# A change to a kernel

A Trainium2 kernel in Tile for eight cores. Each change is traced through the code before it is run; then its result is given, and at the end why.

## The inputs

From the reference program:

~~~python
D_MODEL = 2048
BATCH = 1
SEQ = 512
DEPTH = 1
HEAD_DIM = 64
N_HEADS_TOTAL = D_MODEL // HEAD_DIM
N_HEADS_A = N_HEADS_TOTAL // 4
N_KV_A = N_HEADS_A // 4
N_HEADS_B = N_HEADS_TOTAL // 4
N_HEADS_C = N_HEADS_TOTAL // 2
BLOCK = 128
WINDOW_A = 128
DILATED_PAIRS = ((128, 1), (512, 4), (2048, 16))
N_BUCKETS = 32
T5_MAX_DIST = 2048
D_FF = 256 * (-(-(8 * D_MODEL // 3) // 256))
CONV_WIDTH = 3
EPS = 1e-6
NEG_INF = -1e30
A_Q = N_HEADS_A * HEAD_DIM
A_KV = N_KV_A * HEAD_DIM
B_W = N_HEADS_B * HEAD_DIM
C_W = N_HEADS_C * HEAD_DIM
IN_WIDTH = A_Q + 2 * A_KV + 3 * B_W + 3 * C_W
MIX_WIDTH = A_Q + B_W + C_W
kernel_name = "hymba_style_swa_stickbreak_dilated_convffn"
_drawn_inputs = setup_float32
def setup_float32(seed: int = 0) -> dict:
    key = jax.random.key(0)
    ks = jax.random.split(key, 20)
    f32 = jnp.float32
    def nrm(k, shape, scale):
        return jax.random.normal(k, shape, f32) * scale
    return {
        "x": nrm(ks[0], (BATCH, SEQ, D_MODEL), 1.0),
        "attn_norm": 1.0 + nrm(ks[1], (DEPTH, D_MODEL), 0.02),
        "w_in": nrm(ks[2], (DEPTH, D_MODEL, IN_WIDTH), D_MODEL ** -0.5),
        "a_q_gain": 1.0 + nrm(ks[3], (DEPTH, HEAD_DIM), 0.02),
        "a_k_gain": 1.0 + nrm(ks[4], (DEPTH, HEAD_DIM), 0.02),
        "a_sinks": nrm(ks[5], (DEPTH, N_HEADS_A), 0.5),
        "c_q_gain": 1.0 + nrm(ks[6], (DEPTH, HEAD_DIM), 0.02),
        "c_k_gain": 1.0 + nrm(ks[7], (DEPTH, HEAD_DIM), 0.02),
        "rel_bias_table": nrm(ks[8], (N_BUCKETS, N_HEADS_A + N_HEADS_C), 0.5),
        "mix_out_gain": 1.0 + nrm(ks[9], (DEPTH, MIX_WIDTH), 0.02),
        "w_out": nrm(ks[10], (DEPTH, MIX_WIDTH, D_MODEL), MIX_WIDTH ** -0.5),
        "ffn_norm": 1.0 + nrm(ks[11], (DEPTH, D_MODEL), 0.02),
        "w_up": nrm(ks[12], (DEPTH, D_MODEL, 2 * D_FF), D_MODEL ** -0.5),
        "conv_w": nrm(ks[13], (DEPTH, CONV_WIDTH, 2 * D_FF), CONV_WIDTH ** -0.5),
        "conv_b": nrm(ks[14], (DEPTH, 2 * D_FF), 0.02),
        "w_down": nrm(ks[15], (DEPTH, D_FF, D_MODEL), D_FF ** -0.5),
    }
def setup_float32(seed=0):
    import zlib
    import numpy as np
    out = dict(_drawn_inputs(seed))
    spreads = {}
    factors = {'a_q_gain': 6.564,
     'a_k_gain': 8.0,
     'a_sinks': 57.318,
     'c_q_gain': 5.033,
     'c_k_gain': 5.436,
     'mix_out_gain': 3.636,
     'ffn_norm': 5.068,
     'conv_b': 5.098}
    for name, (base, spread) in spreads.items():
        noise = np.random.default_rng([zlib.crc32(name.encode()), seed]).standard_normal(out[name].shape)
        drawn = base * np.exp(spread * noise) if base else spread * noise
        out[name] = __import__('jax').numpy.asarray(drawn.astype(out[name].dtype))
    for name, factor in factors.items():
        out[name] = (out[name] * factor).astype(out[name].dtype)
    return out
def setup_inputs():
    return {k: jnp.asarray(v).astype(jnp.bfloat16) for k, v in setup_float32(0).items()}
~~~

## The kernel

This version passes the check below. Parts that the changes do not touch are left out, as marked.

~~~python
import math
import numpy as np
import ml_dtypes
import concourse.bass as bass
import concourse.tile as tile
from concourse import mybir
F32, BF, HF = mybir.dt.float32, mybir.dt.bfloat16, mybir.dt.float16
ACT = mybir.ActivationFunctionType
OP = mybir.AluOpType
GROUP = [list(range(8))]
EIGHT = ("core_a", "core_b", "hbm")
EPS = 1e-6
def input_shard_spec():
    return {
        "w_out": (None, None, EIGHT),
        "w_down": (None, None, EIGHT),
        "a_sinks": (None, EIGHT),
        "ffn_norm": (None, EIGHT),
    }
def _bucket(d):
    d = np.maximum(d, 0)
    large = 16 + (np.log(np.maximum(d, 1).astype(np.float32) / np.float32(16)) / np.float32(math.log(128.0))
                  * np.float32(16)).astype(np.int32)
    return np.where(d < 16, d, np.minimum(large, 31))
# ... lines 25 to 48 left out
def kernel(tc, ins, outs):
# ... lines 50 to 57 left out
    with ExitStack() as top, ExitStack() as whole:
        pool = lambda **kw: top.enter_context(tc.tile_pool(**kw))
        cons = pool(name="cons", bufs=1)
        psum = top.enter_context(tc.psum_pool(name="psum", bufs=1))
        work = pool(name="work", bufs=3)
        def bank(tag, bufs):
            def get(shape, dt=F32):
                return psum.tile(shape, dt, name="p" + tag, tag=tag, bufs=bufs)
            return get
        pa, pb, pc = bank("a", 2), bank("b", 3), bank("c", 3)
        E = mybir.EngineType
        manual = lambda: tc.manual_schedule(engines={E.PE, E.Activation, E.DVE, E.Pool})
        def behind(ins, first, cls=mybir.DependencyClass.Sync):
            tc.add_manual_dep(ins.ins, first.ins.name, mybir.DependencyInfo(cls, mybir.DependencyReason.DATA),
                              reason="order")
        long = pool(name="long", bufs=1)
        attp = tc.tile_pool(name="att", bufs=1, side="right")
        att = attp.__enter__()
        p1 = tc.tile_pool(name="p1", bufs=1)
# ... lines 77 to 79 left out
        def load(**kw):
            paced.append(nc.sync.dma_start(**kw))
            if len(paced) > 3:
                behind(paced[-1], paced[-4])
            return paced[-1]
        z0 = long.tile([128, 12288], BF, name="z0", tag="z")
        xn = [z0[:, t * 2048:(t + 1) * 2048] for t in range(4)]
        an = cons.tile([16, 128], BF, name="an")
        c16 = cons.tile([128, 768], HF, name="c16")
        cbf = cons.tile([128, 384], BF, name="cbf")
        oh = cons.tile([32, 640], BF, name="oh")
        lm = cons.tile([3, 640], F32, name="lm")
        const = lambda tl, a, nm: nc.sync.dma_start(out=tl, in_=nc.inline_tensor(a, nm)[:, :])
        const(cbf[:, 0:128], cbn[:, 0:128].copy(), "cbt")
        nc.sync.dma_start(out=an[:], in_=ins["attn_norm"][0].rearrange("(k p) -> k p", p=128))
# ... lines 95 to 98 left out
        def load_in(name, *segs, step=16):
            w = p1c.tile([128, 16, sum(n for _, n in segs)], BF, name=name)
            dst = 0
            for src, n in segs:
                for k in range(0, 16, step):
                    load(out=w[:, k:k + step, dst:dst + n], in_=wv[:, k:k + step, bass.ds(src, n)])
                dst += n
            return w
        const(oh[:], ohn, "oht")
        const(lm[:], lmn, "lmt")
        w_cq = load_in("w_cq", (2304 + pid * 128, 128), step=8)
        const(cbf[:, 128:384], cbn[:, 128:384].copy(), "cbu")
        const(c16[:], c16n, "c16t")
        w_ck = load_in("w_ck", (3328 + pid * 128, 128), step=8)
        w_abq = load_in("w_abq", (pid * 64, 64), (768 + pid * 64, 64))
        w_abk = load_in("w_abk", (512 + kv * 64, 64), (1280 + pid * 64, 64))
        w_v = load_in("w_v", (4352 + pid * 128, 128), (640 + kv * 64, 64), (1792 + pid * 64, 64))
        wo = att.tile([128, 16, 256], BF, name="wo")
        w_out = ins["w_out"][0]
# ... lines 118 to 120 left out
        xres = att.tile([128, 4, 256], BF, name="xres")
        load(out=xres[:], in_=x[:, bass.ds(pid * 256, 256)].rearrange("(t p) c -> p t c", p=128))
        wuv = w_up.rearrange("(k p) c -> p k c", p=128)
        def load_up(w, dst, src, n, step=4):
            return [load(out=w[:, k:k + step, dst:dst + n], in_=wuv[:, k:k + step, bass.ds(src + pid * 704, n)])
                    for k in range(0, 16, step)]
        wu1 = long.tile([128, 16, 640], BF, name="wu1")
        load_up(wu1, 0, 0, 384)
        load_up(wu1, 384, 5632, 256)
        wu2 = long.tile([128, 16, 768], BF, name="wu2", tag="z")
        load_up(wu2, 0, 384, 320)
        ident, tri, ones, strict, big, flip = (c16[:, i * 128:(i + 1) * 128] for i in range(6))
        tab = cons.tile([32, 3], BF, name="tab")
        sm = cons.tile([36, 128], BF, name="sm")
        sink = cons.tile([128, 1], BF, name="sink")
        sinkf = cons.tile([128, 1], F32, name="sinkf")
        cv = cons.tile([8, 768], BF, name="cv")
        c32 = cons.tile([128, 256], F32, name="c32")
        identb, blk, ind = cbf[:, 0:128], cbf[:, 128:256], cbf[:, 256:384]
        ident32, ones32 = c32[:, 0:128], c32[:, 128:256]
        epsc = cons.tile([128, 1], F32, name="epsc")
        mhalf = cons.tile([128, 12], F32, name="mhalf")
        gan = cons.tile([128, 16], BF, name="gan")
        strip = att.tile([128, 3, 512], F32, name="strip")
        vec = cons.tile([3, 640], F32, name="vec")
        vecd = dram.tile([3, 640], F32, name="vecd")
        col = cons.tile([128, 36], F32, name="col")
        qg = cons.tile([128, 2], F32, name="qg")
        colv = cons.tile([128, 6, 8], F32, name="colv")
        mixv = cons.tile([128, 4], F32, name="mixv")
        xT = p1c.tile([128, 16, 512], BF, name="xT")
        kC = att.tile([128, 512], HF, name="kC")
        qC = [att.tile([128, 512], HF, name=f"qC{h}") for h in range(2)]
        kAB = att.tile([128, 512], HF, name="kAB")
        qA = att.tile([128, 512], HF, name="qA")
        qB = att.tile([128, 512], HF, name="qB")
        nqB = att.tile([128, 512], HF, name="nqB")
        v = att.tile([128, 4, 2, 256], HF, name="v")
        gCt = [att.tile([128, 8, 130], F32, name=f"gC{h}") for h in range(2)]
        gC = [g[:].bitcast(BF) for g in gCt]
        gABt = [att.tile([128, 8, 132], F32, name=f"gAB{h}") for h in range(2)]
        gAB = [g[:].bitcast(BF) for g in gABt]
        payCt = [att.tile([128, 130], F32, name=f"payC{h}") for h in range(2)]
        payABt = [att.tile([128, 132], F32, name=f"payAB{h}") for h in range(2)]
        sq2 = [att.tile([128, 256], BF, name=f"sq2{h}") for h in range(4)]
        payXt = [long.tile([128, 129], F32, name=f"payX{t}") for t in range(4)]
        gXt = [long.tile([128, 2, 8, 129], F32, name=f"gX{h}") for h in range(2)]
        gX = [g[:].bitcast(BF) for g in gXt]
        x1 = long.tile([128, 4, 256], F32, name="x1")
        spare = gXt[1][:].rearrange("p a b c -> p (a b c)")
        junk = spare[:, 0:1024].bitcast(BF)
        sp = [[att.tile([128, 256], HF, name=f"sp{h}{j}") for j in range(4)] for h in range(2)]
        aB = [[att.tile([128, 256], HF, name=f"aB{h}{j}") for j in range(4)] for h in range(2)]
        with manual():
            nc.scalar.preload_act_table_set("natural_log_exp_and_others")
            nc.vector.memset(sm[:], 0.0)
            nc.vector.memset(epsc[:], EPS)
            nc.vector.memset(mhalf[:], -0.5)
            rb_t = ins["rel_bias_table"]
            with nc.allow_non_contiguous_dma("three columns"):
                nc.gpsimd.dma_start(out=tab[:, 0:1], in_=rb_t[:, bass.ds(pidg, 1)])
                nc.gpsimd.dma_start(out=tab[:, 1:3], in_=rb_t[:, bass.ds(8 + pidg * 2, 2)])
            for row, nm in ((32, "c_q_gain"), (33, "c_k_gain"), (34, "a_q_gain"), (35, "a_k_gain")):
                nc.gpsimd.dma_start(out=sm[row:row + 1, 0:64], in_=ins[nm][0:1, :])
            nc.gpsimd.dma_start(out=sm[0:2, :], in_=ins["ffn_norm"][0].rearrange("(k p) -> k p", p=128))
            mg = ins["mix_out_gain"]
            nc.gpsimd.dma_start(out=sm[2:3, :], in_=mg[0:1, bass.ds(1024 + pidg * 128, 128)])
            for h in range(2):
                nc.gpsimd.dma_start(out=sm[3:4, 64 * h:64 * h + 64], in_=mg[0:1, bass.ds(512 * h + pidg * 64, 64)])
            nc.gpsimd.dma_start(out=sink[:], in_=ins["a_sinks"][0:1, 0:1].broadcast_to([128, 1]))
            nc.gpsimd.memset(qC[0][64:128], 0.0)
            nc.gpsimd.memset(qC[1][0:64], 0.0)
# ... lines 193 to 199 left out
            def keep_warm(n, a):
                for i in range(n):
                    nc.tensor.matmul(warm[:], lhsT=a[:, 0:128], rhs=a[:, 0:512], start=True, stop=True)
            keep_warm(8, zero)
            ssq = cons.tile([128, 4, 3], F32, name="ssq")
            def square(t, act, i, a, b):
                if act:
                    nc.scalar.activation(junk[:, a:b], xn[t][:, a:b], ACT.Square, accum_out=ssq[:, t, i:i + 1])
                else:
                    nc.vector.tensor_tensor_reduce(junk[:, a:b], xn[t][:, a:b], xn[t][:, a:b], 1.0, 0.0,
                                                   OP.mult, OP.add, ssq[:, t, i:i + 1])
            def turn_x(t, k0, act):
                ps = (pc if act else pa)([128, 8, 128], BF)
                for k in range(8):
                    nc.tensor.transpose(ps[:, k, :], xn[t][:, (k0 + k) * 128:(k0 + k + 1) * 128], identb)
                dst = xT[:, k0:k0 + 8, t * 128:(t + 1) * 128]
                if act:
                    nc.scalar.activation(dst, ps[:], ACT.Copy)
                else:
                    nc.vector.tensor_copy(dst, ps[:])
            def gain(e, w, k0, k1, a=0, b=128):
                e.tensor_tensor(w[:, k0:k1, a:b].bitcast(HF), w[:, k0:k1, a:b],
                                gan[:, k0:k1].unsqueeze(2).broadcast_to([128, k1 - k0, b - a]), OP.mult)
            for t in range(4):
                turn_x(t, 0, False)
                turn_x(t, 8, True)
                if t == 0:
                    ps = pb([128, 16], BF)
                    nc.tensor.transpose(ps[:], an[:], identb[0:16, 0:16])
                    nc.vector.tensor_copy(gan[:], ps[:])
                keep_warm(2 if t < 3 else 7, xn[0])
                if t < 3:
                    square(t, True, 0, 0, 512)
                    square(t, False, 1, 512, 768)
            one2 = cons.tile([2, 128], BF, name="one2")
            nc.vector.memset(one2[:], 1.0)
# ... lines 236 to 238 left out
            nc.vector.memset(ssq[:, 3, 1:2], 0.0)
            gain(nc.vector, w_cq, 0, 8)
            gain(nc.vector, w_cq, 8, 16)
            for a, b in ((0, 512), (512, 640)):
                ps = pb([3, b - a])
# ... lines 244 to 246 left out
            nc.gpsimd.dma_start(out=vecd[:], in_=vec[:])
            square(3, False, 2, 0, 768)
            gain(nc.vector, w_ck, 0, 8)
            gain(nc.vector, w_ck, 8, 16)
            val = cons.tile([128, 4, 2], F32, name="val")
            vhl = cons.tile([128, 4, 2, 2], BF, name="vhl")
            rows2 = spare[0:2, 1536:2048].bitcast(BF).rearrange("p (a b) -> p a b", a=2)
            rbc = spare[:, 1024:1536]
            def row_norms():
                m = work.tile([128, 4], F32, name="m", tag="w0", bufs=12)
                nc.vector.tensor_reduce(m[:], ssq[:], mybir.AxisListType.X, OP.add)
                nc.vector.tensor_scalar(m[:], m[:], 1.0 / 2048, EPS, OP.mult, OP.add)
                nc.vector.tensor_scalar(val[:, :, 0], m[:], EPS, None, OP.mult)
                ln = work.tile([128, 4], F32, name="ln", tag="w0", bufs=12)
                nc.scalar.activation(ln[:], m[:], ACT.Ln)
                nc.scalar.activation(val[:, :, 1], ln[:], ACT.Exp, scale=-0.5)
                nc.vector.tensor_copy(vhl[:, :, :, 0], val[:])
                nc.vector.tensor_tensor(vhl[:, :, :, 1], val[:], vhl[:, :, :, 0], OP.subtract)
            def row_turn():
                for i in range(2):
                    ps = pb([2, 512])
                    for t in range(4):
                        nc.tensor.matmul(ps[:, t * 128:(t + 1) * 128], lhsT=vhl[:, t, i, :], rhs=identb, start=True, stop=True)
                    nc.scalar.activation(rows2[:, i, :], ps[:], ACT.Copy)
            def row_spread():
                ps = pb([128, 512])
                nc.tensor.matmul(ps[:], lhsT=one2[:], rhs=rows2[:, 1, :], start=True, stop=True)
                nc.scalar.activation(rbc, ps[:], ACT.Copy)
# ... lines 275 to 280 left out
            class Proj:
                def __init__(self, w, lo, n, bank=pa):
                    self.w, self.k, self.n, self.ts = w, 0, n, slice(lo, lo + n)
                    self.ps = bank([128, n])
                def run(self, n):
                    for k in range(self.k, self.k + n):
                        nc.tensor.matmul(self.ps[:], lhsT=self.w[:, k, :].bitcast(HF), rhs=xT[:, k, self.ts], start=(k == 0), stop=(k == 15))
                    self.k += n
                def square(self, rows):
                    self.sq = work.tile([128, 512], BF, name="sq", tag="w1", bufs=8)
                    nc.scalar.activation(self.sq[0:rows, 0:self.n], self.ps[0:rows], ACT.Square)
                def norm(self, dst, gain, rows, rev):
                    n = self.n
                    ms = pc([128, n])
                    nc.tensor.matmul(ms[0:rows], lhsT=blk[0:rows, 0:rows], rhs=self.sq[0:rows, 0:n], start=True, stop=False)
                    nc.tensor.matmul(ms[0:rows], lhsT=one2[:, 0:rows], rhs=rows2[:, 0, self.ts], start=False, stop=True)
                    rs = work.tile([128, 512], F32, name="rs", tag="w2", bufs=5)
                    nc.scalar.activation(rs[0:rows, 0:n], ms[0:rows], ACT.Ln)
                    nc.scalar.activation(rs[0:rows, 0:n], rs[0:rows, 0:n], ACT.Exp, scale=-0.5)
                    for d, a, b in dst:
                        f = (lambda t: t.rearrange("p (i q) -> p i q", q=128)) if rev else (lambda t: t)
                        o = f(d[:, self.ts])[:, :, ::-1] if rev else d[:, self.ts]
                        nc.vector.scalar_tensor_tensor(o, f(self.ps[a:b]), gain[a:b], f(rs[a:b, 0:n]), OP.mult, OP.mult)
            class Soft:
                def __init__(self, q, k, strip_h, i, lo, sinks):
                    self.n = n = (i + 1 - lo) * 128
                    self.lo, self.i, self.sinks = lo, i, sinks
                    self.strip_h = strip_h
                    s = self.s = pb([128, n])
                    nc.tensor.matmul(s[:], lhsT=q[:, i * 128:(i + 1) * 128], rhs=k[:, lo * 128:(i + 1) * 128],
                                     start=True, stop=True)
                def exps(self):
                    n, s, sinks, strip_h = self.n, self.s, self.sinks, self.strip_h
                    neg = work.tile([128, 512], F32, name="neg", tag="w2", bufs=5)
                    st = self.st = work.tile([128, 4], F32, name="st", tag="w0", bufs=12)
                    nc.vector.tensor_tensor_reduce(neg[:, 0:n], s[:], strip_h[:, 512 - n:512], 1.0, -3e38, OP.add, OP.max, st[:, 0:1])
                    if sinks:
                        nc.vector.tensor_scalar(st[:, 1:2], st[:, 0:1], sinkf[:], -1.0, OP.max, OP.mult)
                    else:
                        nc.vector.tensor_scalar(st[:, 1:2], st[:, 0:1], -1.0, None, OP.mult)
                    p = self.p = work.tile([128, 512], HF, name="p", tag="w3", bufs=4)
                    nc.scalar.activation(p[:, 0:n], neg[:, 0:n], ACT.Exp, bias=st[:, 1:2], accum_out=st[:, 2:3])
                    if sinks:
                        nc.scalar.activation(st[:, 3:4], sinkf[:], ACT.Exp, bias=st[:, 1:2])
                def scale(self):
                    st = self.st
                    if self.sinks:
                        nc.vector.tensor_tensor(st[:, 2:3], st[:, 2:3], st[:, 3:4], OP.add)
                    ri = work.tile([128, 1], F32, name="ri", tag="w0", bufs=12)
                    nc.vector.reciprocal(ri[:], st[:, 2:3])
                    fr = self.fr = work.tile([128, 128], HF, name="fr", tag="w1", bufs=8)
                    nc.vector.tensor_scalar(fr[:], flip, ri[:], None, OP.mult)
                def turn(self):
                    p, n, fr = self.p, self.n, self.fr
                    self.ps = pc([128, n])
                    for j in range(n // 128):
                        nc.tensor.matmul(self.ps[:, j * 128:(j + 1) * 128], lhsT=p[:, j * 128:(j + 1) * 128], rhs=fr[:],
                                         start=True, stop=True)
                def keep(self, act):
                    self.pt = att.tile([128, self.n], HF, name="pt", tag=f"pt{self.n}", bufs=4)
                    if act:
                        nc.scalar.activation(self.pt[:], self.ps[:], ACT.Copy)
                    else:
                        nc.vector.tensor_copy(self.pt[:], self.ps[:])
            class Values:
                def __init__(self, t):
                    self.t = t
                    self.ps = pa([128, 2, 2, 64])
                    for k in range(16):
                        nc.tensor.matmul(self.ps[:].rearrange("p a b c -> p (a b c)"), lhsT=xT[:, k, t * 128:(t + 1) * 128],
                                         rhs=w_v[:, k, :].bitcast(HF), start=(k == 0), stop=(k == 15))
                def keep(self):
                    r = val[:, self.t, 1:2]
                    nc.vector.tensor_scalar(v[:, self.t, :, 0:64], self.ps[:, :, 0, :], r, None, OP.mult)
                    nc.scalar.activation(v[:, self.t, :, 192:256], self.ps[:, :, 1, :], ACT.Copy, scale=r)
            def span(hh, j):
                return max(hh * 256, j * 128), hh * 256 + 256
            def stick_z(hh, j):
                a, b = span(hh, j)
                z = pc([128, b - a])
                nc.tensor.matmul(z[:], lhsT=kAB[:, j * 128:(j + 1) * 128], rhs=qB[:, a:b], start=True, stop=True)
                return z
            def stick_l(hh, j, z):
                a, b = span(hh, j)
                az = work.tile([128, 512], F32, name="az", tag="w2", bufs=5)
                nc.scalar.activation(az[:, 0:b - a], z[:], ACT.Abs)
                nc.scalar.activation(az[:, 0:b - a], az[:, 0:b - a], ACT.Exp, scale=-1.0)
                nc.scalar.activation(az[:, 0:b - a], az[:, 0:b - a], ACT.Ln, bias=1.0)
                return az
            def stick_sp(hh, j, z, az):
                a, b = span(hh, j)
                o = a - hh * 256
                nc.vector.scalar_tensor_tensor(sp[hh][j][:, o:256], z[:], 0.0, az[:, 0:b - a], OP.max, OP.add)
                if j >= 2 * hh:
                    nc.vector.tensor_tensor(sp[hh][j][:, o:o + 128], sp[hh][j][:, o:o + 128], strict, OP.mult)
            def stick_e(hh, j):
                a, b = span(hh, j)
                o = a - hh * 256
                e = pb([128, 256])
                nc.tensor.matmul(e[:, o:256], lhsT=kAB[:, j * 128:(j + 1) * 128], rhs=nqB[:, a:b], start=True, stop=False)
                if j >= 2 * hh:
                    nc.tensor.matmul(e[:, o:o + 128], lhsT=ident, rhs=big, start=False, stop=False)
                for jj in range(j + 1, 2 * hh + 2):
                    oo = span(hh, jj)[0] - hh * 256
                    nc.tensor.matmul(e[:, oo:256], lhsT=ones, rhs=sp[hh][jj][:, oo:256], start=False, stop=False)
                nc.tensor.matmul(e[:, o:256], lhsT=tri, rhs=sp[hh][j][:, o:256], start=False, stop=True)
                nc.scalar.activation(aB[hh][j][:, o:256], e[:, o:256], ACT.Exp, scale=-1.0)
            cq = Proj(w_cq, 0, 512)
            gain(nc.gpsimd, w_abk, 0, 16)
            gain(nc.gpsimd, w_v, 0, 16)
            nc.gpsimd.dma_start(out=cv[0:6, 0:704],
                                in_=ins["conv_w"][0].rearrange("i (h c) -> (i h) c", h=2)[:, bass.ds(pidg * 704, 704)])
            nc.gpsimd.dma_start(out=cv[6:8, 0:704],
                                in_=ins["conv_b"].rearrange("o (h c) -> (o h) c", h=2)[:, bass.ds(pidg * 704, 704)])
            nc.gpsimd.tensor_copy(cv[:, 704:768], cv[:, 640:704])
            cq.run(16)
            row_norms()
            cq.square(128)
            ck = Proj(w_ck, 0, 512)
            gain(nc.vector, w_abq, 0, 8)
            gain(nc.vector, w_abq, 8, 16)
            ck.run(6)
            row_turn()
            ck.run(6)
            ps = pb([128, 36], BF)
            nc.tensor.transpose(ps[:], sm[:], identb[0:36, 0:36])
# ... lines 407 to 409 left out
            cq.norm([(qC[0][0:64], 0, 64), (qC[1][64:128], 64, 128)], qg[:, 0:1], 128, True)
            ck.run(4)
            ck.square(128)
            HALF = [slice(0, 256), slice(256, 512)]
            def finish_q(p, hh):
                hs = HALF[hh]
                nc.vector.scalar_tensor_tensor(qB[64:128, hs], p.ps[64:128], 0.125, rbc[64:128, hs], OP.mult, OP.mult)
                p.square(64)
            def finish_k(p, hh):
                hs = HALF[hh]
                nc.vector.tensor_tensor(kAB[64:128, hs], p.ps[64:128], rbc[64:128, hs], OP.mult)
                p.square(64)
            norm_q = lambda p: p.norm([(qA[0:64], 0, 64)], qg[:, 1:2], 64, True)
            norm_k = lambda p: p.norm([(kAB[0:64], 0, 64)], col[:, 35:36], 64, False)
            minus = lambda hh: nc.gpsimd.tensor_scalar(nqB[64:128, HALF[hh]], qB[64:128, HALF[hh]], -1.0, None, OP.mult)
            abq = Proj(w_abq, 0, 256, pb)
            abq.run(6)
            ck.norm([(kC, 0, 128)], col[:, 33:34], 128, False)
            abq.run(10)
            finish_q(abq, 0)
        if True:
            abk = Proj(w_abk, 0, 256)
            gain(nc.vector, w_v, 0, 16, 128, 192)
            gain(nc.vector, w_v, 0, 16, 192, 256)
            start_c = lambda i, h: lambda: Soft(qC[h], kC, strip[:, 1 + h, :], i, 0, False)
            start_a = lambda i: lambda: Soft(qA, kAB, strip[:, 0, :], i, max(0, i - 1), True)
            soft, start = [], [f for hh in range(2) for f in
                               [start_c(i, h) for i in (2 * hh, 2 * hh + 1) for h in range(2)] + [start_a(2 * hh), start_a(2 * hh + 1)]]
            def begin(u):
                if u < 12:
                    soft.append(start[u]())
            zs, ls = {}, {}
            begin(0)
            abk.run(8)
            soft[0].exps()
            norm_q(abq)
            begin(1)
            minus(0)
            abk.run(8)
            soft[1].exps()
            begin(2)
            soft[0].scale()
            sticks = [[(0, 1), (0, 0)], [], [(1, 3)], [(1, 2)], [(1, 1)], [(1, 0)]]
            def step(u, fill, n=None, early=False, mid=None):
                soft[u].turn()
                if u + 2 < 12:
                    soft[u + 2].exps()
                if early:
                    fill()
                begin(u + 3)
                if u + 1 < 12:
                    soft[u + 1].scale()
                if mid:
                    mid()
                if n is not None:
                    stage = lambda m: sticks[m] if 0 <= m < 6 else []
                    for s in stage(n):
                        zs[s] = stick_z(*s)
                    for s in stage(n - 2):
                        stick_sp(*s, zs[s], ls[s])
                    for s in stage(n - 1):
                        ls[s] = stick_l(*s, zs[s])
                    for s in stage(n - 3):
                        stick_e(*s)
                if not early:
                    fill()
                soft[u].keep(u % 3 == 1)
            vals = []
            def value(t):
                vals.append(Values(t))
                if len(vals) > 1:
                    vals[-2].keep()
            finish_k(abk, 0)
            step(0, lambda: value(0))
            norm_k(abk)
            step(1, lambda: value(1), early=True)
            abq1 = Proj(w_abq, 256, 256)
            step(2, lambda: abq1.run(16), 0)
            finish_q(abq1, 1)
            minus(1)
            vals[-1].keep()
        def mix_c(hh):
            o = pa([128, 256])
            for i in (0, 1):
                for h in range(2):
                    for j in range(2 * hh + i + 1):
                        nc.tensor.matmul(o[:, i * 128:(i + 1) * 128], lhsT=v[:, j, 0, h * 128:(h + 1) * 128],
                                         rhs=soft[6 * hh + 2 * i + h].pt[:, j * 128:(j + 1) * 128], start=(h == 0 and j == 0),
                                         stop=(h == 1 and j == 2 * hh + i))
            return o
        def mix_ab(hh):
            o = pa([128, 256])
            for i in (0, 1):
                q = 2 * hh + i
                for j in range(q + 1):
                    nc.tensor.matmul(o[:, i * 128:(i + 1) * 128], lhsT=v[:, j, 1, 128:256],
                                     rhs=aB[hh][j][:, i * 128:(i + 1) * 128], start=(j == 0), stop=False)
                lo = max(0, q - 1)
                for j in range(lo, q + 1):
                    nc.tensor.matmul(o[:, i * 128:(i + 1) * 128], lhsT=v[:, j, 1, 0:128],
                                     rhs=soft[6 * hh + 4 + i].pt[:, (j - lo) * 128:(j - lo + 1) * 128], start=False, stop=(j == q))
            return o
        def mixed(o, pay, gain, sq):
            nc.scalar.activation(sq[:], o[:], ACT.Square)
            nc.vector.tensor_scalar(pay[:, 0:128].bitcast(BF), o[:], gain, None, OP.mult)
        def send(cc, n, dst, src, stats, sq, width):
            if stats:
                st = pb([128, 2, width])
                for t in range(2):
                    nc.tensor.matmul(st[:, t, :], lhsT=sq[:, t * 128:(t + 1) * 128],
                                     rhs=ind[:, 0:2] if width == 2 else ind[:, 2:3], start=True, stop=True)
                nc.scalar.activation(src[:, 128:128 + 2 * width], st[:].rearrange("p a b -> p (a b)"), ACT.Copy)
            inc = cc.remote_dma_broadcast_einops(dst[:], src[:], remote_sem=cc.sems[n], repeat="R p f -> S p R f")
            return inc, cc.last_trigger
        last_exp = []
        def token_scale(name, g, n, width, act):
            r = long.tile([128, n], F32, name=name)
            nc.vector.tensor_reduce(r[:], g.rearrange("p r f -> p f r"), mybir.AxisListType.X, OP.add)
            if act:
                nc.vector.tensor_scalar(r[:], r[:], 1.0 / width, None, OP.mult)
                nc.scalar.activation(r[:], r[:], ACT.Ln, bias=epsc[:])
                last_exp.append(nc.scalar.activation(r[:], r[:], ACT.Exp, scale=-0.5))
            else:
                nc.vector.tensor_scalar(r[:], r[:], 1.0 / width, EPS, OP.mult, OP.add)
                nc.gpsimd.tensor_tensor(r[:], r[:], mhalf[:, 0:n], OP.pow)
            return r
        class Out:
            def __init__(self, hh):
                self.hh = hh
                self.pc, self.pab = {}, {}
            def rc(self, act):
                self.rC = token_scale(f"rC{self.hh}", gCt[self.hh][:, :, 128:130], 2, 1024, act)
            def rab(self, act):
                self.rAB = token_scale(f"rAB{self.hh}", gABt[self.hh][:, :, 128:132], 4, 512, act)
            def c_mm(self, t, bank):
                hh = self.hh
                ps = self.pc[t] = bank([128, 256])
                for k in range(8):
                    nc.tensor.matmul(ps[:], lhsT=gC[hh][:, k, t * 128:(t + 1) * 128], rhs=wo[:, k, :], start=(k == 0), stop=(k == 7))
            def c_add(self, t):
                i = 2 * self.hh + t
                nc.vector.scalar_tensor_tensor(x1[:, i, :], self.pc[t][:], self.rC[:, t:t + 1], xres[:, i, :], OP.mult, OP.add)
            def ab_mm(self, t, *banks):
                hh = self.hh
                ps = self.pab[t] = [bank([128, 256]) for bank in banks]
                for k in range(8):
                    for b in range(2):
                        nc.tensor.matmul(ps[b][:], lhsT=gAB[hh][64 * b:64 * b + 64, k, t * 128:(t + 1) * 128],
                                         rhs=wo[64 * b:64 * b + 64, 8 + k, :], start=(k == 0), stop=(k == 7))
            def ab_add(self, t):
                xt = x1[:, 2 * self.hh + t, :]
                for b in range(2):
                    nc.vector.scalar_tensor_tensor(xt, self.pab[t][b][:], self.rAB[:, 2 * t + b:2 * t + b + 1], xt, OP.mult, OP.add)
                jk = work.tile([128, 256], BF, name="jk", tag="w1", bufs=8)
                nc.scalar.activation(jk[:], xt, ACT.Square, accum_out=payXt[2 * self.hh + t][:, 128:129])
            def turn(self, cc, n, t):
                hh = self.hh
                pay = payXt[2 * hh + t]
                ps = pb([128, 2, 128])
                for h in range(2):
                    nc.tensor.transpose(ps[:, h, :], x1[:, 2 * hh + t, h * 128:(h + 1) * 128], ident32)
                nc.vector.tensor_scalar(pay[:, 0:64].bitcast(BF), ps[:, 0, :], col[:, 0:1], None, OP.mult)
                nc.scalar.activation(pay[:, 64:128].bitcast(BF), ps[:, 1, :], ACT.Copy, scale=col[:, 1:2])
                dst = gXt[hh][:, t]
                inc = cc.remote_dma_broadcast_einops(dst, pay[:], remote_sem=cc.sems[n], repeat="R p f -> S p R f")
                cc.wait_inc(cc.sems[n], inc, acquire=[dst])
                return cc.last_trigger
        outp = [Out(0), Out(1)]
        gate_w = lambda t: (lambda k: wu1[:, k, t * 128:(t + 1) * 128]) if t < 3 else \
            (lambda k: wu2[:, k, (t - 3) * 128:(t - 2) * 128])
        up_w = lambda t: (lambda k: wu1[:, k, 384 + t * 128:512 + t * 128]) if t < 2 else \
            (lambda k: wu2[:, k, 384 + (t - 2) * 128:512 + (t - 2) * 128])
        tiles = [f for t in range(5) for f in ((gate_w(t), lambda i, t=t: colv[:, t, 2 * i:2 * i + 1]),
                                               (up_w(t), lambda i, t=t: colv[:, t, 2 * i + 1:2 * i + 2]))]
        tiles.append((lambda k: wu2[:, k, 256:384], lambda i: mixv[:, i:i + 1]))
        turns = [0]
        def up(hh, m):
            turns[0] += 1
            ps = (pa if turns[0] % 5 < 2 else pb)([128, 256])
            for k in range(16):
                nc.tensor.matmul(ps[:].rearrange("p (t q) -> p t q", t=2), lhsT=tiles[m][0](k), rhs=gX[hh][:, :, k // 2, (k % 2) * 128:(k % 2) * 128 + 128],
                                 start=(k == 0), stop=(k == 15))
            return ps
        def row_scale(hh, act, part=3, r=None):
            if part & 1:
                r = token_scale(f"r2{hh}", gXt[hh][:, :, :, 128].rearrange("p t r -> p r t"), 2, 2048, act)
            if part == 1:
                return r
            ps = pc([128, 256])
            for t in range(2):
                dg = work.tile([128, 128], F32, name="dg", tag="w1", bufs=8)
                nc.vector.tensor_scalar(dg[:], ident32, r[:, t:t + 1], None, OP.mult)
                nc.tensor.matmul(ps[:, t * 128:(t + 1) * 128], lhsT=ones32, rhs=dg[:], start=True, stop=True)
            nc.vector.tensor_copy(r2b[:, hh * 256:hh * 256 + 256], ps[:])
        def conv_a(hh, m, ps):
            tap = tiles[m][1]
            o = 4 + hh * 256
            nc.vector.tensor_tensor(U[:, m, o:o + 256], ps[:], r2b[:, o - 4:o + 252], OP.mult)
            c = work.tile([128, 256], BF, name="c", tag="w1", bufs=8)
            nc.scalar.activation(c[:], U[:, m, o:o + 256], ACT.Identity, bias=tap(3), scale=tap(2))
            return c
        def conv_b(hh, m, c):
            tap = tiles[m][1]
            o = 4 + hh * 256
            nc.vector.scalar_tensor_tensor(c[:], U[:, m, o - 1:o + 255], tap(1), c[:], OP.mult, OP.add)
            nc.vector.scalar_tensor_tensor(c[:], U[:, m, o - 2:o + 254], tap(0), c[:], OP.mult, OP.add)
            return c
        def conv(hh, m, ps):
            return conv_b(hh, m, conv_a(hh, m, ps))
        gates = {}
        def act_piece(cc, n0, hh, m, c):
            t = m // 2
            if m % 2 == 0 and m < 10:
                s = gates[hh] = work.tile([128, 256], BF, name="s", tag="w1", bufs=8)
                nc.scalar.activation(s[:], c[:], ACT.Silu)
                return
            if m < 10:
                a = work.tile([128, 256], BF, name="a", tag="w1", bufs=8)
                nc.vector.tensor_tensor(a[:], gates[hh][:], c[:], OP.mult)
            else:
                s = work.tile([128, 256], BF, name="s", tag="w1", bufs=8)
                nc.scalar.activation(s[64:128], c[0:64], ACT.Silu)
                a = work.tile([128, 128], BF, name="a5", tag="w1", bufs=8)
                for b in range(2):
                    nc.vector.tensor_tensor(a[64 * b:64 * b + 64], s[64:128, b * 128:b * 128 + 128],
                                            c[64:128, b * 128:b * 128 + 128], OP.mult)
            g = gact[hh][t]
            inc = cc.remote_dma_broadcast_einops(g[:], a[:], remote_sem=cc.sems[n0 + t], repeat="R p f -> S p R f")
            cc.wait_inc(cc.sems[n0 + t], inc, acquire=[g[:]])
        with tc.collective(replica_groups=GROUP, shared_outs=[g[0][:] for g in (gCt, gABt, gXt)] + [g[1][:] for g in (gCt, gABt)],
                           sems=6) as cc:
            def exchange(n, g, *a):
                inc, trig = send(cc, n, g, *a)
                cc.wait_inc(cc.sems[n], inc, acquire=[g[:]])
                return trig
            abk1 = Proj(w_abk, 256, 256)
            step(3, lambda: abk1.run(16), 1)
            norm_q(abq1)
            finish_k(abk1, 1)
            norm_k(abk1)
            o_c = mix_c(0)
            mixed(o_c, payCt[0], col[:, 2:3], sq2[0])
            step(4, lambda: None, 2)
            exchange(0, gCt[0], payCt[0], True, sq2[0], 1)
            step(5, lambda: value(2), 3)
            o_ab = mix_ab(0)
            mixed(o_ab, payABt[0], col[:, 3:4], sq2[1])
            step(6, lambda: value(3), 4)
            vals[-1].keep()
            trig = exchange(1, gABt[0], payABt[0], True, sq2[1], 2)
            ps = pb([128, 6, 8], BF)
            for t in range(6):
                nc.tensor.transpose(ps[:, t, :], cv[:, t * 128:(t + 1) * 128], identb[0:8, 0:8])
            nc.vector.tensor_copy(colv[:], ps[:])
            nc.gpsimd.tensor_copy(mixv[0:64], colv[0:64, 5, 0:8:2])
            nc.gpsimd.tensor_copy(mixv[64:128], colv[64:128, 5, 1:8:2])
            p1.__exit__(None, None, None)
            late = pool(name="late", bufs=1)
            gact = [[late.tile([128, 8, 256 if t < 5 else 128], BF, name=f"gact0{t}", tag=f"ga{t}") for t in range(6)]]
            U = late.tile([128, 11, 516], BF, name="U")
            r2b = late.tile([128, 512], F32, name="r2b")
            whole.enter_context(manual())
            if True:
                outp[0].rc(True)
                outp[0].c_mm(0, pb)
                outp[0].c_mm(1, pb)
                outp[0].c_add(0)
                outp[0].c_add(1)
                def mid():
                    outp[0].rab(True)
                    outp[0].ab_mm(0, pb, pa)
                    outp[0].ab_mm(1, pb, pa)
                    outp[0].ab_add(0)
                    outp[0].ab_add(1)
                    outp[0].turn(cc, 2, 0)
                    trigs.append(outp[0].turn(cc, 5, 1))
                trigs = []
                step(7, lambda: None, 5, mid=mid)
                trigX = trigs[0]
                step(8, lambda: None, 6)
                step(9, lambda: None, 7)
                step(10, lambda: None, 8)
                nc.gpsimd.memset(U[:, :, 0:4], 0.0)
                o_c = mix_c(1)
                mixed(o_c, payCt[1], col[:, 2:3], sq2[2])
                exchange(3, gCt[1], payCt[1], True, sq2[2], 1)
                r20 = row_scale(0, True, 1)
                ps = up(0, 0)
                row_scale(0, True, 2, r20)
                step(11, lambda: None)
                o_ab = mix_ab(1)
                mixed(o_ab, payABt[1], col[:, 3:4], sq2[3])
                exchange(4, gABt[1], payABt[1], True, sq2[3], 2)
                nxt = up(0, 1)
                behind(nc.scalar.preload_act_table_set("silu_and_others"), last_exp[-1])
                act_piece(None, 0, 0, 0, conv(0, 0, ps))
                ps = nxt
            for l in load_up(wu2, 384, 5632 + 256, 384) + load_up(wu2, 320, 5632 + 640, 64, step=16):
                behind(l, trigX)
        with tc.collective(replica_groups=GROUP, shared_outs=[gXt[1][:]] + [g[:] for g in gact[0]], sems=8) as cc:
            o1 = outp[1]
            for m in range(1, 11):
                nxt = up(0, m + 1) if m < 10 else None
                c = conv_a(0, m, ps)
                if m == 1:
                    o1.rc(False)
                    o1.rab(False)
                    o1.c_mm(0, pc)
                    o1.c_mm(1, pc)
                if m == 2:
                    o1.c_add(0)
                    o1.c_add(1)
                    o1.ab_mm(0, pc, pc)
                if m == 3:
# ... lines 724 to 729 left out
                if m == 7:
                    r21 = row_scale(1, False, 1)
                if m == 9:
                    row_scale(1, False, 2, r21)
                act_piece(cc, 2, 0, m, conv_b(0, m, c))
                ps = nxt
        attp.__exit__(None, None, None)
        ffn = pool(name="ffn", bufs=1, side="right")
        gact.append([ffn.tile([128, 8, 256 if t < 5 else 128], BF, name=f"gact1{t}") for t in range(6)])
        wd = ffn.tile([128, 8, 6, 256], BF, name="wd")
        wdv = ins["w_down"][0].rearrange("(r q) c -> r q c", r=8)
        loads = []
        for r in range(8):
            loads.append(nc.sync.dma_start(out=wd[:, r, 0:5, :], in_=wdv[r, 0:640, :].rearrange("(t p) c -> p t c", p=128)))
        for b in (0, 64):
            loads.append(nc.sync.dma_start(out=wd[b:b + 64, :, 5, :], in_=wdv[:, 640:704, :].rearrange("r p c -> p r c")))
        behind(loads[0], trigX)
        for i in range(2, len(loads)):
            behind(loads[i], loads[i - 2])
        fin = ffn.tile([128, 4, 256], BF, name="fin")
        gfin = [ffn.tile([128, 8, 256], BF, name=f"gfin{t}") for t in range(2)]
        with tc.collective(replica_groups=GROUP, shared_outs=[g[:] for g in gact[1] + gfin], sems=8) as cc:
            if True:
                ps = up(1, 0)
                for m in range(11):
                    nxt = up(1, m + 1) if m < 10 else None
                    act_piece(cc, 0, 1, m, conv(1, m, ps))
                    ps = nxt
                def down(hh, fin_sems):
                    pd = [pc([128, 256]) for _ in range(2)]
                    for r in range(8):
                        for t in range(2):
                            nc.tensor.matmul(pd[t][:], lhsT=gact[hh][5][64 * t:64 * t + 64, r, :],
                                             rhs=wd[64 * t:64 * t + 64, r, 5, :], start=(r == 0), stop=False)
                    for t in range(2):
                        for tt in range(5):
                            for r in range(8):
                                nc.tensor.matmul(pd[t][:], lhsT=gact[hh][tt][:, r, t * 128:(t + 1) * 128], rhs=wd[:, r, tt, :],
                                                 start=False, stop=(tt == 4 and r == 7))
                        ti = 2 * hh + t
                        nc.vector.tensor_tensor(fin[:, ti, :], pd[t][:], x1[:, ti, :], OP.add)
                        yield ti
                def gather(cc, n, ti):
                    inc = cc.remote_dma_broadcast_einops(gfin[ti][:], fin[:, ti, :], remote_sem=cc.sems[n], repeat="R p f -> S p R f")
                    cc.wait_inc(cc.sems[n], inc, acquire=[gfin[ti][:]])
                    nc.sync.dma_start(out=out[0, ti * 128:(ti + 1) * 128, :], in_=gfin[ti][:].rearrange("p a b -> p (a b)"))
                for ti in down(0, 6):
                    gather(cc, 6 + ti, ti)
        gfin += [late.tile([128, 8, 256], BF, name=f"gfin{t}", tag=f"ga{t}") for t in (2, 3)]
        with tc.collective(replica_groups=GROUP, shared_outs=[g[:] for g in gfin[2:]], sems=2) as cc:
            if True:
                for ti in down(1, 0):
                    gather(cc, ti - 2, ti)
~~~

## The check

Each version is built for the chip and then run in the instruction-level simulator with its race detector on. The run must end, and the outputs must be finite and agree with the reference within bounds. A version can fail by a data race, a semaphore race, a deadlock, NaN or inf, wrong values, a read of memory that it has not written, or a refusal by the build. The simulator fills memory that was never written with NaN and refuses most reads of bytes that still belong to an earlier tile. Tile gives a tile its slot at its first write; tiles of one tag take their slots in the order in which the code first writes them, while other ready work may be reordered; a deadlock over slots is found when the kernel is built. The race detector takes semaphore waits and drains, with what follows from them, as order. Queue order serves between TensorE's matmuls and transposes, except in the row-tile case below; on another engine it does not order a compute instruction's write after an earlier compute instruction's read, whatever the distance. It also counts as data races, when nothing orders them, two engines on one PSUM bank and 32-partition quadrant, reads included; two matmuls from different row tiles of one tiling mode into one bank and quadrant; and two Pool instructions in which different Q7 cores both read or both write the same 16 partitions, the cores being counted from each operand's start partition. A wait on an engine's compute instruction covers its earlier compute instructions. Most reads of SBUF or PSUM bytes last written under another tensor's name are refused, padding included.

## Change 1, to the kernel above

~~~diff
--- before.py
+++ after.py
@@ -171,7 +171,8 @@
         junk = spare[:, 0:1024].bitcast(BF)
         sp = [[att.tile([128, 256], HF, name=f"sp{h}{j}") for j in range(4)] for h in range(2)]
         aB = [[att.tile([128, 256], HF, name=f"aB{h}{j}") for j in range(4)] for h in range(2)]
-        with manual():
+        whole.enter_context(manual())
+        if True:
             nc.scalar.preload_act_table_set("natural_log_exp_and_others")
             nc.vector.memset(sm[:], 0.0)
             nc.vector.memset(epsc[:], EPS)
@@ -429,8 +430,6 @@
             finish_q(abq, 0)
         if True:
             abk = Proj(w_abk, 0, 256)
-            gain(nc.vector, w_v, 0, 16, 128, 192)
-            gain(nc.vector, w_v, 0, 16, 192, 256)
             start_c = lambda i, h: lambda: Soft(qC[h], kC, strip[:, 1 + h, :], i, 0, False)
             start_a = lambda i: lambda: Soft(qA, kAB, strip[:, 0, :], i, max(0, i - 1), True)
             soft, start = [], [f for hh in range(2) for f in
@@ -439,55 +438,65 @@
                 if u < 12:
                     soft.append(start[u]())
             zs, ls = {}, {}
-            begin(0)
-            abk.run(8)
-            soft[0].exps()
-            norm_q(abq)
-            begin(1)
-            minus(0)
-            abk.run(8)
-            soft[1].exps()
-            begin(2)
-            soft[0].scale()
-            sticks = [[(0, 1), (0, 0)], [], [(1, 3)], [(1, 2)], [(1, 1)], [(1, 0)]]
-            def step(u, fill, n=None, early=False, mid=None):
+            sticks = [[(1, 3), (1, 2)], [(1, 1)], [(1, 0)]]
+            def step(u, fill=None, n=None, mid=None):
                 soft[u].turn()
                 if u + 2 < 12:
                     soft[u + 2].exps()
-                if early:
-                    fill()
                 begin(u + 3)
                 if u + 1 < 12:
                     soft[u + 1].scale()
                 if mid:
                     mid()
                 if n is not None:
-                    stage = lambda m: sticks[m] if 0 <= m < 6 else []
+                    stage = lambda m: sticks[m] if 0 <= m < 3 else []
+                    for s in stage(n - 1):
+                        stick_sp(*s, zs[s], ls[s])
                     for s in stage(n):
                         zs[s] = stick_z(*s)
+                    for s in stage(n):
+                        ls[s] = stick_l(*s, zs[s])
                     for s in stage(n - 2):
-                        stick_sp(*s, zs[s], ls[s])
-                    for s in stage(n - 1):
-                        ls[s] = stick_l(*s, zs[s])
-                    for s in stage(n - 3):
                         stick_e(*s)
-                if not early:
+                if fill:
                     fill()
                 soft[u].keep(u % 3 == 1)
-            vals = []
-            def value(t):
-                vals.append(Values(t))
-                if len(vals) > 1:
-                    vals[-2].keep()
+            begin(0)
+            begin(1)
+            abk.run(8)
+            soft[0].exps()
+            norm_q(abq)
+            abk.run(8)
+            soft[1].exps()
+            begin(2)
+            minus(0)
+            soft[0].scale()
             finish_k(abk, 0)
-            step(0, lambda: value(0))
+            abq1 = Proj(w_abq, 256, 256)
+            abq1.run(8)
             norm_k(abk)
-            step(1, lambda: value(1), early=True)
-            abq1 = Proj(w_abq, 256, 256)
-            step(2, lambda: abq1.run(16), 0)
+            for j in (1, 0):
+                zs[j] = stick_z(0, j)
+            for j in (1, 0):
+                ls[j] = stick_l(0, j, zs[j])
+            step(0, lambda: abq1.run(8))
+            gain(nc.vector, w_v, 0, 16, 128, 192)
+            gain(nc.vector, w_v, 0, 16, 192, 256)
+            step(1)
+            for j in (1, 0):
+                stick_sp(0, j, zs[j], ls[j])
+            vals = [Values(0)]
             finish_q(abq1, 1)
+            step(2)
             minus(1)
-            vals[-1].keep()
+            norm_q(abq1)
+            vals[0].keep()
+            for j in (1, 0):
+                stick_e(0, j)
+            vals.append(Values(1))
+            step(3)
+            vals[1].keep()
+            abk1 = Proj(w_abk, 256, 256)
         def mix_c(hh):
             o = pa([128, 256])
             for i in (0, 1):
@@ -642,21 +651,17 @@
                 inc, trig = send(cc, n, g, *a)
                 cc.wait_inc(cc.sems[n], inc, acquire=[g[:]])
                 return trig
-            abk1 = Proj(w_abk, 256, 256)
-            step(3, lambda: abk1.run(16), 1)
-            norm_q(abq1)
-            finish_k(abk1, 1)
-            norm_k(abk1)
             o_c = mix_c(0)
             mixed(o_c, payCt[0], col[:, 2:3], sq2[0])
-            step(4, lambda: None, 2)
+            step(4, lambda: abk1.run(8))
             exchange(0, gCt[0], payCt[0], True, sq2[0], 1)
-            step(5, lambda: value(2), 3)
+            step(5, lambda: abk1.run(8))
             o_ab = mix_ab(0)
             mixed(o_ab, payABt[0], col[:, 3:4], sq2[1])
-            step(6, lambda: value(3), 4)
-            vals[-1].keep()
+            finish_k(abk1, 1)
+            vals.append(Values(2))
             trig = exchange(1, gABt[0], payABt[0], True, sq2[1], 2)
+            norm_k(abk1)
             ps = pb([128, 6, 8], BF)
             for t in range(6):
                 nc.tensor.transpose(ps[:, t, :], cv[:, t * 128:(t + 1) * 128], identb[0:8, 0:8])
@@ -668,12 +673,15 @@
             gact = [[late.tile([128, 8, 256 if t < 5 else 128], BF, name=f"gact0{t}", tag=f"ga{t}") for t in range(6)]]
             U = late.tile([128, 11, 516], BF, name="U")
             r2b = late.tile([128, 512], F32, name="r2b")
-            whole.enter_context(manual())
             if True:
+                step(6, lambda: vals.append(Values(3)), 0)
+                vals[2].keep()
                 outp[0].rc(True)
                 outp[0].c_mm(0, pb)
+                outp[0].c_add(0)
+                step(7, None, 1)
+                vals[3].keep()
                 outp[0].c_mm(1, pb)
-                outp[0].c_add(0)
                 outp[0].c_add(1)
                 def mid():
                     outp[0].rab(True)
@@ -684,11 +692,10 @@
                     outp[0].turn(cc, 2, 0)
                     trigs.append(outp[0].turn(cc, 5, 1))
                 trigs = []
-                step(7, lambda: None, 5, mid=mid)
+                step(8, None, 2, mid=mid)
                 trigX = trigs[0]
-                step(8, lambda: None, 6)
-                step(9, lambda: None, 7)
-                step(10, lambda: None, 8)
+                step(9, None, 3)
+                step(10, None, 4)
                 nc.gpsimd.memset(U[:, :, 0:4], 0.0)
                 o_c = mix_c(1)
                 mixed(o_c, payCt[1], col[:, 2:3], sq2[2])
@@ -696,7 +703,7 @@
                 r20 = row_scale(0, True, 1)
                 ps = up(0, 0)
                 row_scale(0, True, 2, r20)
-                step(11, lambda: None)
+                step(11)
                 o_ab = mix_ab(1)
                 mixed(o_ab, payABt[1], col[:, 3:4], sq2[3])
                 exchange(4, gABt[1], payABt[1], True, sq2[3], 2)
~~~

### Trace

1. The diff, in order.
 - `whole.enter_context(manual())` moves to the start, so PE, Activation, DVE and Pool keep code order throughout.
 - The two DVE gains on `w_v` columns 128:256 move after `step(0)`.
 - `sticks` now holds only half 1. In `step`, `early` goes, and the stage order becomes sp, z, l, e.
 - The opening becomes `begin(0)`, `begin(1)`, and so on. Half-0 sticks are written out, and `abq1` moves earlier. `Values(0)` and `Values(1)` are explicit.
 - In the first collective, `abk1.run` is split over steps 4 and 5. `Values(2)` precedes `exchange(1)`.
 - `step(6, lambda: vals.append(Values(3)), 0)` now stands after `p1.__exit__(None, None, None)` and after the `late` tiles are created.
 - Steps 7 to 10 take n = 1 to 4, and `mid` moves to step 8.

2. Tag b (3 slots) at the opening. `abq`, s0 and s1 fill three slots. `begin(2)` needs one more. `soft[0].exps()` reads s0 and `norm_q(abq)` reads `abq`, and both stand before `begin(2)` on DVE. Neither waits for a later PE instruction: `norm_q` needs its `ms` matmul, which is issued before `begin(2)`. No cycle forms.

3. Tag a (2 slots). `abk` takes cq's slot and `abq1` takes ck's; both earlier tiles were read by their norms. `Values(0)` needs `abk` freed, and `norm_k(abk)` stands earlier. `Values(1)` needs `abq1` or `Values(0)` freed, and `norm_q(abq1)` and `vals[0].keep()` precede it. `abk1 = Proj(...)` only calls tile(). Its first write is in step 4, after `mix_c(0)` writes `o_c`, at which point both Values tiles are kept. In step 5 `abk1` stays live; `mix_ab(0)` takes the other slot. `mixed` frees it for `Values(2)`. `norm_k(abk1)` then frees the slot for `Values(3)`.

4. Tag c (3 slots). z(0,1) and z(0,0) stay live until their `stick_sp` after `step(1)`, which leaves one slot. `step(0)` turns into it and `keep` empties it at the end; `step(1)` does the same. In step 6 the turn tile, z(1,3) and z(1,2) make exactly three, with `ms` of `norm_k(abk1)` already read by Ln. In step 7 the turn uses the slot freed by `keep(6)`, and `stick_sp` frees two before z(1,1). In step 8, z(1,1) and the turn tile coexist, and `stick_sp` again precedes z(1,0). Closed.

5. Tag b later. In step 8, s11 is live until step 9's exps. `ab_mm(0, pb, pa)` and `ab_mm(1, pb, pa)` add two, making three. The transposes of `turn` need another, and `ab_add(0)` stands before them. `stick_e` then frees each of its tiles by its own Exp.

6. Work tags. w2 (5 slots) holds az01, az00, the rs tiles of `norm` and successive neg tiles; each neg is freed by an earlier Exp, and each az or rs by a DVE read. An sq from `finish_q(abq1, 1)` crosses one `fr` on w1. All fit.

7. Are the values written before they are used? z(0,j) needs `kAB[:,0:256]` in both row halves: `finish_k` and `norm_k` precede it. `stick_e(0,j)` needs `nqB` half 0, from `minus(0)`. `Values(0)` needs all of `w_v`: Pool gained columns 0:128 and DVE the rest before it. `mix_c(0)` needs v for j = 0, 1 and pt of units 0 to 3; step 3 keeps the last. `mix_ab(0)` needs `aB[0]` and pt 4, 5, kept in steps 4 and 5. Half 1 at n = 0..4: z/l(1,3),(1,2) at 0, sp at 1, e at 2; (1,0) gets z at 2, sp at 3, e at 4. Thus `aB[1]` is complete before `mix_ab(1)`. Unit 10 reads `kAB[:,128:384]` after `norm_k(abk1)`. These values are right.

8. Do the dictionary keys clash? Half 0 uses integers 1 and 0, while half 1 uses tuples. They do not.

9. Does Pool order under manual close a loop? `exchange(0)` sends what ACT and DVE produced earlier; each core sends before it waits. `mixv` follows both exchanges, and nothing needed for them waits on `mixv`. No loop is visible.

10. What does `Values(3)` read? Its code is `lhsT=xT[:, k, t * 128:(t + 1) * 128]` with `rhs=w_v[:, k, :].bitcast(HF)`. Both are `p1c` tiles: `xT = p1c.tile(...)`, and `load_in` calls `p1c.tile`. The line that binds `p1c` is among the left-out lines 77 to 79; the printed `p1 = tc.tile_pool(name="p1", bufs=1)` and the single `p1.__exit__` point to `p1c` being that pool's entered handle. Before the change, the last use, `step(6, lambda: value(3), 4)`, stood above the exit. Now sixteen matmuls reading `xT` and `w_v` come below it.

11. Who owns those bytes then? `late` opens right after the exit. Its tiles need 5·4096 + 2048 bytes for `gact`, 11352 for `U` and 2048 for `r2b`, about 36 KB. p1's tiles hold 16384 for `xT`, 8192 for `w_v` and 4·4096 for the other weights: 40 KB, so `late` fits where p1 stood. Could the reads still precede the overwrites? `U` is first written by the Pool memset after `step(10)`, `r2b` and `gact` later still. So wrong data from an overwrite is unlikely. The use itself remains: the tiles are accessed after their pool has closed. No printed line keeps the pool open for them.

12. Weighing. Slots, order and values hold everywhere else. The one certain irregularity is `Values(3)` using `xT` and `w_v` past `p1.__exit__`. It is met while the kernel is traced, before any run, so a refusal of a released tile is the forecast; a simulator refusal is second. A pass remains possible if a release counts accessors traced after the exit, since every `late` write comes later.

Verdict before the run: the build refuses it (chance of passing: 36 in 100).

### Result

The version passed the check.

## Why change 1 passed

A near version deadlocked:

~~~text
concourse.bass_interp.DeadlockException: Deadlock detected!
Tile pc_950 (needed by I-951, InstMatmult from kernel.py::338) is waiting for a slot of tag 'c' of pool 'psum' (bufs=3); all of that tag's slots are held by pc_870, pc_872, pc_926.
If the tiles on a line above must be live at the same time, raise bufs= for their tag or give some of them another tag.
Core 0, ins I-952, InstMatmult from kernel.py::338 deadlocked waiting for instruction I-951, InstMatmult from kernel.py::338 to start in instruction I-952
Core 0, ins I-953, InstMatmult from kernel.py::338 deadlocked waiting for instruction I-951, InstMatmult from kernel.py::338 to start in instruction I-953
[cut]
~~~

From that version to this one:

~~~diff
--- before.py
+++ after.py
@@ -451,11 +451,11 @@
                 if n is not None:
                     stage = lambda m: sticks[m] if 0 <= m < 3 else []
+                    for s in stage(n - 1):
+                        stick_sp(*s, zs[s], ls[s])
                     for s in stage(n):
                         zs[s] = stick_z(*s)
+                    for s in stage(n):
+                        ls[s] = stick_l(*s, zs[s])
                     for s in stage(n - 2):
-                        stick_sp(*s, zs[s], ls[s])
-                    for s in stage(n - 1):
-                        ls[s] = stick_l(*s, zs[s])
-                    for s in stage(n - 3):
                         stick_e(*s)
                 if fill:
@@ -704,5 +704,5 @@
                 ps = up(0, 0)
                 row_scale(0, True, 2, r20)
-                step(11, None, 5)
+                step(11)
                 o_ab = mix_ab(1)
                 mixed(o_ab, payABt[1], col[:, 3:4], sq2[3])
~~~

The deciding place is tag `c`, three slots, at the turn of `step(8, None, 2, mid=mid)`. What keeps it right is the lag inside `step`: `stick_sp` serves `stage(n - 1)`, one step after the z, with `stick_l` in the z's own stage. DVE thus has its reads of z(1,3) and z(1,2) in step 7, ahead of the `mid()` of step 8, and of the z tiles only z(1,1) is still unread at `soft[8].turn()`.

The near version's `stick_sp` read a z two steps after it was written. Counting one id for each tile and each instruction in the printed code from pc_870 and pc_872, as z(1,3) and z(1,2), lands exactly on pc_926 for z(1,1) and on pc_950 for the turn of step 8. z(1,1) itself got a slot: `keep` of unit 7 on ACT did not need it. The turn then waited for `stick_sp` of (1,3), which DVE holds in order behind `mid()`. There `ab_add` needs `ab_mm`, which PE holds behind that same turn. That is a cycle.

The message gives the first half of the rule, that all slots of the tag are held; the code gives the second, that the release of the tiles in them stands behind the waiter. The kernel before the change kept the two-stage lag, but started one half-1 z per step, so at most two were held at any turn. The build refused the near version, so no program reached a chip.

The trace in hindsight. Step 12 went wrong. Step 10 saw rightly that `step(6, lambda: vals.append(Values(3)), 0)` reads `xT` and `w_v` below `p1.__exit__(None, None, None)`, and step 12 called this "the one certain irregularity". Step 12 assumed that Tile refuses an access traced after a pool's exit; no printed line or page states such a rule. The run shows that no refusal came.

Step 11 had already shown that no overwrite comes first: the first `late` write printed is `nc.gpsimd.memset(U[:, :, 0:4], 0.0)`, after `step(10, None, 4)`, and a tile takes its slot at its first write. Step 12 named the way out, that a release counts accessors traced after the exit, and still forecast a refusal by the build. Whether `p1c` is the handle of `p1` stands in lines left out, so "certain" was too strong on that count as well.

Step 4 counted tag `c` correctly for steps 6, 7 and 8. It did not say that `mid` makes `stick_sp` depend on the turn, which is why the earlier read is needed. The byte counts of step 11 hold.

To carry over. When stages of a software pipeline are merged under a fixed engine order, count the PSUM tiles still unread at each turn, and check whether their reader stands behind work that needs that turn. Do not count a late access as a fault without a stated rule that forbids it.
